# A change to a kernel

A Trainium2 kernel in Tile. Each change is traced through the code before it is run; then its result is given, and at the end why.

## The reference

~~~python
import jax, jax.numpy as jnp
from jax import lax
import numpy as np
D_MODEL = 1024
BATCH = 1
SEQ = 512
DEPTH = 1
D_CONV = D_MODEL // 2
CONV_W = 3
D_RWKV = D_MODEL // 2
HEAD_SIZE = 64
N_HEADS = D_RWKV // HEAD_SIZE
DECAY_LORA = 64
ICLR_LORA = 64
GATE_LORA = 128
GN_EPS = 64e-5
D_FF = 2816
RMS_EPS = 1e-6
COLS_A = 3 * D_CONV
COLS_B = 3 * D_RWKV + DECAY_LORA + ICLR_LORA + GATE_LORA
COLS_G = 2 * D_MODEL
COLS_IN = COLS_A + COLS_B + COLS_G
SPLIT_B = [D_RWKV, 2 * D_RWKV, 3 * D_RWKV, 3 * D_RWKV + DECAY_LORA, 3 * D_RWKV + DECAY_LORA + ICLR_LORA]
kernel_name = "hybrid_shortconv_rwkv7_macaron"
def rms_norm(x, g):
    xf = x.astype(jnp.float32)
    y = xf * lax.rsqrt(jnp.mean(xf * xf, axis=-1, keepdims=True) + RMS_EPS)
    return (y * g.astype(jnp.float32)).astype(x.dtype)
def swiglu(x, w_gate, w_up, w_down):
    return (jax.nn.silu(x @ w_gate) * (x @ w_up)) @ w_down
def token_shift(p):
    return jnp.pad(p, ((0, 0), (1, 0), (0, 0)))[:, :-1]
def causal_dwconv(u, w):
    return lax.conv_general_dilated(
        u, w[:, None, :].astype(u.dtype), window_strides=(1,),
        padding=[(CONV_W - 1, 0)], dimension_numbers=("NWC", "WIO", "NWC"),
        feature_group_count=u.shape[-1])
def wkv7_scan(r, w, k, v, a, b):
    bsz, _, h, n = r.shape
    def step(S, inp):
        r_t, w_t, k_t, v_t, a_t, b_t = inp
        sa = jnp.einsum("bhvk,bhk->bhv", S, a_t)
        S = S * w_t[:, :, None, :] + sa[..., None] * b_t[:, :, None, :] + v_t[..., None] * k_t[:, :, None, :]
        y = jnp.einsum("bhvk,bhk->bhv", S, r_t)
        return S, y
    xs = tuple(jnp.moveaxis(t, 1, 0) for t in (r, w, k, v, a, b))
    S0 = jnp.zeros((bsz, h, n, n), jnp.float32)
    _, ys = lax.scan(step, S0, xs)
    return jnp.moveaxis(ys, 0, 1)
def setup_inputs(seed: int = 0) -> dict:
    key = jax.random.key(seed)
    ks = iter(jax.random.split(key, 40))
    f32 = jnp.float32
    def nrm(shape, scale):
        return jax.random.normal(next(ks), shape, f32) * scale
    def gain(shape):
        return 1.0 + 0.01 * jax.random.normal(next(ks), shape, f32)
    L = DEPTH
    return {
        "x": jax.random.normal(next(ks), (BATCH, SEQ, D_MODEL), f32),
        "ffn1_norm": gain((L, D_MODEL)),
        "ffn1_w_gate": nrm((L, D_MODEL, D_FF), D_MODEL ** -0.5),
        "ffn1_w_up": nrm((L, D_MODEL, D_FF), D_MODEL ** -0.5),
        "ffn1_w_down": nrm((L, D_FF, D_MODEL), D_FF ** -0.5),
        "mix_norm": gain((L, D_MODEL)),
        "w_in": nrm((L, D_MODEL, COLS_IN), D_MODEL ** -0.5),
        "conv_w": nrm((L, CONV_W, D_CONV), CONV_W ** -0.5),
        "w_out_a": nrm((L, D_CONV, D_MODEL), D_CONV ** -0.5),
        "mu_b": jax.random.uniform(next(ks), (L, COLS_B), f32),
        "w0": nrm((L, D_RWKV), 0.5) - 0.5,
        "w_decay_up": nrm((L, DECAY_LORA, D_RWKV), 0.5 * DECAY_LORA ** -0.5),
        "a0": nrm((L, D_RWKV), 0.1),
        "w_iclr_up": nrm((L, ICLR_LORA, D_RWKV), ICLR_LORA ** -0.5),
        "w_gate_up": nrm((L, GATE_LORA, D_RWKV), GATE_LORA ** -0.5),
        "k_k": 0.85 + nrm((L, D_RWKV), 0.05),
        "k_a": 1.0 + nrm((L, D_RWKV), 0.05),
        "r_k": nrm((L, N_HEADS, HEAD_SIZE), 0.1),
        "ln_x_w": gain((L, D_RWKV)),
        "ln_x_b": nrm((L, D_RWKV), 0.01),
        "w_out_b": nrm((L, D_RWKV, D_MODEL), D_RWKV ** -0.5),
        "w_o": nrm((L, D_MODEL, D_MODEL), D_MODEL ** -0.5),
        "ffn2_norm": gain((L, D_MODEL)),
        "ffn2_w_gate": nrm((L, D_MODEL, D_FF), D_MODEL ** -0.5),
        "ffn2_w_up": nrm((L, D_MODEL, D_FF), D_MODEL ** -0.5),
        "ffn2_w_down": nrm((L, D_FF, D_MODEL), D_FF ** -0.5),
        "final_norm": gain((D_MODEL,)),
    }
def token_mixer(h, w_in, conv_w, w_out_a, mu_b, w0, w_decay_up, a0, w_iclr_up,
                w_gate_up, k_k, k_a, r_k, ln_x_w, ln_x_b, w_out_b, w_o):
    bsz, t, _ = h.shape
    f32 = jnp.float32
    p = h @ w_in
    pa, pb, pg = jnp.split(p, [COLS_A, COLS_A + COLS_B], axis=-1)
    b_gate, c_gate, u = jnp.split(pa, 3, axis=-1)
    y_a = (b_gate * causal_dwconv(c_gate * u, conv_w)) @ w_out_a
    pb = pb + (token_shift(pb) - pb) * mu_b
    r, k, v, xw, xa, xg = jnp.split(pb, SPLIT_B, axis=-1)
    w_log = -jax.nn.softplus(-(w0 + jnp.tanh(xw) @ w_decay_up)) - 0.5
    decay = jnp.exp(-jnp.exp(w_log.astype(f32)))
    iclr = jax.nn.sigmoid(a0 + xa @ w_iclr_up)
    g = jax.nn.sigmoid(xg) @ w_gate_up
    def heads(z):
        return z.astype(f32).reshape(bsz, t, N_HEADS, HEAD_SIZE)
    kk = heads(k * k_k)
    kk = kk / jnp.maximum(jnp.sqrt(jnp.sum(kk * kk, axis=-1, keepdims=True)), 1e-12)
    k = k * (1.0 + (iclr - 1.0) * k_a)
    rh, kh, vh, ah = heads(r), heads(k), heads(v), heads(iclr)
    y = wkv7_scan(rh, heads(decay), kh, vh, -kk, kk * ah)
    mu = jnp.mean(y, axis=-1, keepdims=True)
    var = jnp.mean(jnp.square(y - mu), axis=-1, keepdims=True)
    y = (y - mu) * lax.rsqrt(var + GN_EPS)
    y = (y * ln_x_w.astype(f32).reshape(N_HEADS, HEAD_SIZE)
         + ln_x_b.astype(f32).reshape(N_HEADS, HEAD_SIZE))
    y = y + jnp.sum(rh * kh * r_k.astype(f32), axis=-1, keepdims=True) * vh
    y = y.reshape(bsz, t, D_RWKV).astype(h.dtype)
    y_b = (y * g) @ w_out_b
    g_a, g_b = jnp.split(pg, 2, axis=-1)
    merged = jax.nn.sigmoid(g_a) * y_a + jax.nn.sigmoid(g_b) * y_b
    return merged @ w_o
def reference(x, ffn1_norm, ffn1_w_gate, ffn1_w_up, ffn1_w_down, mix_norm, w_in,
              conv_w, w_out_a, mu_b, w0, w_decay_up, a0, w_iclr_up, w_gate_up,
              k_k, k_a, r_k, ln_x_w, ln_x_b, w_out_b, w_o, ffn2_norm,
              ffn2_w_gate, ffn2_w_up, ffn2_w_down, final_norm):
    for l in range(DEPTH):
        x = x + 0.5 * swiglu(rms_norm(x, ffn1_norm[l]), ffn1_w_gate[l], ffn1_w_up[l], ffn1_w_down[l])
        x = x + token_mixer(rms_norm(x, mix_norm[l]), w_in[l], conv_w[l], w_out_a[l], mu_b[l],
                            w0[l], w_decay_up[l], a0[l], w_iclr_up[l], w_gate_up[l],
                            k_k[l], k_a[l], r_k[l], ln_x_w[l], ln_x_b[l], w_out_b[l], w_o[l])
        x = x + 0.5 * swiglu(rms_norm(x, ffn2_norm[l]), ffn2_w_gate[l], ffn2_w_up[l], ffn2_w_down[l])
    return rms_norm(x, final_norm)
_first_inputs = setup_inputs
def setup_inputs(seed=0):
    import zlib
    import numpy as np
    out = dict(_first_inputs(seed))
    spreads = {}
    factors = {'ffn1_norm': 8.0,
     'mix_norm': 5.644,
     'w_decay_up': 27.656,
     'a0': 5.055,
     'k_k': 64.0,
     'k_a': 3.816,
     'ln_x_w': 64.0,
     'ln_x_b': 64.0,
     'ffn2_norm': 64.0,
     'final_norm': 31.304,
     'w0': 8.0}
    for name, (base, spread) in spreads.items():
        noise = np.random.default_rng([zlib.crc32(name.encode()), seed]).standard_normal(out[name].shape)
        drawn = base * np.exp(spread * noise) if base else spread * noise
        out[name] = __import__('jax').numpy.asarray(drawn.astype(out[name].dtype))
    for name, factor in factors.items():
        out[name] = (out[name] * factor).astype(out[name].dtype)
    return out
_narrow_inputs = setup_inputs
def setup_inputs(seed=0):
    out = dict(_narrow_inputs(seed))
    wider = {'k_k': 12.0, 'ln_x_w': 12.0, 'ln_x_b': 12.0, 'ffn2_norm': 4.5, 'final_norm': 6.3}
    for name, times in wider.items():
        mean = out[name].mean()
        out[name] = (mean + times * (out[name] - mean)).astype(out[name].dtype)
    return out
_drawn_inputs = setup_inputs
def setup_inputs(seed=0):
    import zlib
    import numpy as np
    out = dict(_drawn_inputs(seed))
    spreads = {}
    factors = {}
    for name, (base, spread) in spreads.items():
        noise = np.random.default_rng([zlib.crc32(name.encode()), seed]).standard_normal(out[name].shape)
        drawn = base * np.exp(spread * noise) if base else spread * noise
        out[name] = __import__('jax').numpy.asarray(drawn.astype(out[name].dtype))
    for name, factor in factors.items():
        out[name] = (out[name] * factor).astype(out[name].dtype)
    return out
~~~

## The kernel

This version passes the check below. Parts that the changes do not touch are left out, as marked.

~~~python
import heapq
import re
from contextlib import ExitStack
import numpy as np
import concourse.bass as bass
import concourse.tile as tile
from concourse import mybir
from concourse._compat import with_exitstack
F32 = mybir.dt.float32
F32R = mybir.dt.float32r
AF = mybir.ActivationFunctionType
ALU = mybir.AluOpType
P = 128
S = 512
D = 1024
KT = D // P
DFF = 2816
FT = DFF // P
FJ = FT // 2
KH = KT // 2
HS = 64
NP = 4
NH = 8
NQ = S // P
CH = 64
NC = S // CH
# ... lines 27 to 33 stand in the diff
MIXER = steps("low", 1) + steps("key", 1) + steps("conv", 1) + steps("key", NP, 1) + steps("inv", 1) + steps("conv", NP, 1)
MIXER += steps("rec", NP) + steps("val", NP) + steps("lg", 1) + steps("pair", 2) + steps("ga", 2) + steps("pair", NP, 2)
MIXER += steps("ga", KT, 2) + steps("gb", KT)
UP = (0, 1, 5, 4, 6, 7, 3)
UP_ORDER = [(j, b) for j in range(EARLY) for b in UP[:2]] + [(j, b) for j in range(EARLY) for b in UP[2:]]
UP_ORDER += [(j, b) for j in range(EARLY, FJ) for b in UP]
DOWN_ORDER = (0, 2, 5, 4, 6, 3, 7)
VEC = {}
_o = 0
for _n, _c in (("ffn1_norm", 8), ("mu_b", 14), ("conv_w", 12), ("w0", 4), ("a0", 4),
               ("k_k", 4), ("k_a", 4), ("r_k", 4), ("ln_x_w", 4), ("ln_x_b", 4)):
    VEC[_n] = _o
    _o += _c
NVEC = _o
CST = {"ident": 0, "blk": 128, "strict": 256, "incl": 320, "scan": 384}
NCST = 384 + S
HC = NC // 2
class Part:
# ... lines 52 to 56 left out
    def keyed(self, key):
        return Part(self.tile, self.steps, self.arr, key)
    def keys(self):
        return self.key if isinstance(self.key, list) else [self.key]
    def meets(self, k):
        return k is None or self.key is None or k in self.keys()
    def bitcast(self, dt):
        return Part(self.tile, self.steps + (lambda ap: ap.bitcast(dt),), self.arr, self.key)
# ... lines 65 to 68 left out
    def rearrange(self, pat, **ax):
        left, right = [[g.strip("()").split() for g in re.findall(r"\([^)]*\)|\S+", side)] for side in pat.split("->")]
        dims = {}
        for g, n in zip(left, self.arr.shape):
            known = int(np.prod([ax.get(d, 1) for d in g]))
            for d in g:
                dims[d] = ax.get(d, n // known)
        flat = [d for g in left for d in g]
        a = self.arr.reshape([dims[d] for d in flat]).transpose([flat.index(d) for g in right for d in g])
        a = a.reshape([int(np.prod([dims[d] for d in g])) for g in right])
# ... lines 79 to 87 left out
class Slot:
    def __init__(self, pool, shape, dt, tag, name):
        self.pool, self.shape, self.dt, self.tag, self.name = pool, tuple(shape), dt, tag, name
        self.users, self.state, self.made, self.place, self.held = [], {}, None, None, {}
        self.psum, self.dram = tag == "ps", tag == "dram"
    def real(self):
        if self.made is None:
            self.made = self.pool.tile(list(self.shape), self.dt, tag=f"{self.tag}{self.place}" if self.place is not None else self.name, name=self.name)
        return self.made
TABLES = {AF.Silu: "silu", AF.Sigmoid: "sigmoid", AF.Tanh: "sigmoid", AF.Exp: "exp", AF.Sqrt: "sqrt"}
class Op:
    __slots__ = ("i", "ways", "deps", "outs", "left", "ready", "table", "end", "eng", "start", "port")
class Plan:
# ... lines 101 to 103 left out
    def spare(self, tag, ahead):
        return max([n for d, n in self.SPARE.get(tag, ()) if ahead > d], default=0)
# ... lines 106 to 115 left out
    def cost(eng, method, kw, out, parts):
        n = max([out.free] + [p.free for p in parts]) if eng != "PE" else out.free
# ... lines 118 to 126 left out
        if eng == "ACT":
            aps = sum(isinstance(kw.get(k), Part) for k in ("scale", "bias", "accum_out"))
            return (50 if parts and parts[0].tile.psum else 95) + n / 1.2 + 93 * aps
        if eng == "DVE":
            if method == "reciprocal":
                return 70 + 6.25 * n
            if method == "tensor_scalar" or (method == "tensor_copy" and not parts[0].tile.psum):
# ... lines 134 to 142 left out
    def add(self, ways, out, parts, extra=(), table=None):
        op = Op()
        op.port = sum(isinstance(p.tile, Slot) and not p.tile.psum and not p.tile.dram and p.free > 1 for p in parts)
        op.i, op.ways, op.table, op.outs = len(self.ops), ways, table, []
# ... lines 147 to 175 left out
    def order(self):
# ... lines 177 to 198 left out
        front, now, done = 0, 0.0, 0
# ... lines 200 to 316 left out
class Recorder:
# ... lines 318 to 320 left out
    def __getattr__(self, method):
        def record(*args, **kw):
# ... lines 323 to 326 left out
            out = kw.get("out", kw.get("ap"))
            extra = [kw["accum_out"]] if "accum_out" in kw else []
            parts = [v for k, v in kw.items() if isinstance(v, Part) and k not in ("out", "ap", "accum_out")]
            if method == "matmul" and not kw["start"]:
                parts.append(out)
            ways = {}
            for e in self.names:
                m = {"copy": "copy" if e == "ACT" else "tensor_copy"}.get(method, method)
# ... lines 335 to 344 left out
                some = out if isinstance(out, Part) else parts[0]
                ways[e] = (self.plan.cost(e, m, kw, some, parts), emit, size)
            if not isinstance(out, Part):
                hold = parts[0]
                return self.plan.add(ways, hold.keyed("dram"), parts, extra)
            return self.plan.add(ways, out, parts, extra, TABLES.get(kw.get("func")))
        return record
@with_exitstack
def layer_kernel(ctx: ExitStack, tc: tile.TileContext, xT, x, vecs, cst, gu1, dn1, win, wout, wo, gu2, dn2, lora, gateup, gmix, gff2, gfin, out):
    nc = tc.nc
    plan = Plan(tc, {"t2k": 61, "xh": 1, "xl": 1, "raw": 4, "whi": 4, "wlo": 4, "inv": 2, "ps": 8})
    V, A, G, T, Q = (Recorder(plan, e) for e in ("DVE", "ACT", "POOL", "PE", "SP"))
    VG = Recorder(plan, "DVE", "POOL")
# ... lines 358 to 360 left out
    wp = ctx.enter_context(tc.tile_pool(name="wp", bufs=1))
# ... lines 362 to 365 left out
    def t2k(name, shape=None, dt=F32):
        return Part(Slot(big, shape or [P, S], dt, "t2k", name))
    def wide(name):
        return Part(Slot(big, [P, S + 8], F32, "t2k", name))
    def psum(name="ps", shape=None):
        return Part(Slot(psp, shape or [P, S], F32, "ps", name))
# ... lines 372 to 380 left out
    one = fixed("one", [P, P])
# ... lines 382 to 385 left out
    scanm = cs[:, CST["scan"]:CST["scan"] + S]
    def mask4(which, rows):
        m = cs[rows, CST[which]:CST[which] + CH]
# ... lines 389 to 391 left out
    Q.dma_start(out=vec, in_=vecs)
    V.memset(eps_r, RMS_EPS)
    V.memset(eps_g, GN_EPS)
    V.tensor_scalar(out=omu, in0=vec[:, VEC["mu_b"]:VEC["mu_b"] + 14], scalar1=-1.0, scalar2=1.0, op0=ALU.mult, op1=ALU.add)
    G.memset(one, 1.0)
    warm = fixed("warm", [P, 1])
    A.activation(out=warm, in_=eps_r, func=AF.Identity)
    ps = psum("ps_warm")
    for _ in range(9):
        T.matmul(ps[:, 0:P], lhsT=one, rhs=one, start=True, stop=True)
    V.tensor_copy(out=ones_r, in_=one)
    V.tensor_scalar(out=oka, in0=vec[:, VEC["k_a"]:VEC["k_a"] + NP], scalar1=-1.0, scalar2=1.0, op0=ALU.mult, op1=ALU.add)
    stream = []
    def transfer(to, of, add):
        return lambda: G.dma_start(out=to, in_=of, max_dma_last_dim=8192, **({"accum_op": ALU.add} if add else {}))
    queue = []
    TURN = (0, 1, 2, 3, 4, 5, 9, 13)
    def staggered(groups):
        slots = [(8 * i + t, op) for i, g in enumerate(groups) for t, op in zip(TURN, g)]
        queue.extend(op for _, op in sorted(slots, key=lambda x: x[0]))
    def up_sums(name, w):
        got, groups = {}, []
        for j0 in range(0, FJ, 2):
            groups.append([])
            n = min(2, FJ - j0)
            f1, f2, f3, f4 = fs = [Part(Slot(dram, [n, P, D], F32, "dram", f"{name}{f}_{j0}")) for f in range(4)]
            for to, of, add in ((f1, 2, 0), (f3, 0, 0), (f2, 0, 0), (f4, 1, 0), (f1, 3, 1), (f3, 2, 1), (f2, f1, 1), (f4, f2, 1)):
                src = w[j0:j0 + n, of] if isinstance(of, int) else of
                groups[-1].append(transfer(to.rearrange("j p d -> p j d"), src.rearrange("j p d -> p j d"), add))
            for j in range(n):
                for f in range(4):
# ... lines 423 to 433 stand in the diff
                groups[-1].append(transfer(to, w[of, :, js] if isinstance(of, int) else of, add))
            for j in range(j0, j0 + n, 2):
                for f in range(4):
                    got[f, j] = fs[f][:, (j - j0) * S:min(j - j0 + 2, n) * S]
        staggered(groups)
        return got
# ... lines 440 to 451 stand in the diff
    def step_sums(n=1):
        for _ in range(n):
            nxt = next(summing, None)
            if nxt:
                at = len(plan.ops) - 1
                nxt().deps.add(at)
    for ft in range(FT):
        for gu in range(2):
            stream.append((gu1[ft, :, gu * D:(gu + 1) * D], D))
    down_stream(dn1, downs1)
    takes = {"low": lambda i: [24], "key": lambda i: [16 + i], "rec": lambda i: [12 + i], "val": lambda i: [20 + i], "lg": lambda i: [25],
             "conv": lambda i: [4 + i, 8 + i, i], "gb": lambda i: [34 + i]}
    for what, i in MIXER:
        if what == "ga":
            stream.append((win[26 + i], D))
            stream.append((wout[0, i // 2, :, (i % 2) * S:(i % 2 + 1) * S], S))
        else:
            for ct in takes.get(what, lambda i: [])(i):
# ... lines 470 to 477 stand in the diff
    pos = [0, 0]
    lo_eng = [V]
    def make(n, parts=1):
        new = []
        for src, w in stream[len(made):n]:
            raw = Part(Slot(wp, [P, D], F32, "raw", "raw"))
            hi = Part(Slot(wp, [P, D], F32R, "whi", "whi"))
            lo = Part(Slot(wp, [P, D], F32R, "wlo", "wlo"))
            new.append((src, w, raw, hi, lo))
            made.append((hi, lo))
        for i in range(parts):
            for src, w, raw, hi, lo in new:
                js = slice(i * w // parts, (i + 1) * w // parts)
                key = i if parts > 1 else None
                Q.dma_start(out=raw[:, js].keyed(key), in_=src[:, js])
                A.copy(out=hi[:, js].keyed(key), in_=raw[:, js].keyed(key))
                lo_eng[0].tensor_tensor(out=lo[:, js].keyed(key), in0=raw[:, js].keyed(key), in1=hi[:, js].keyed(key).bitcast(F32),
                                        op=ALU.subtract)
                yield
    def weights(ahead=2):
        i = pos[0]
        pos[0] += 1
        for _ in make(i + 1 + ahead):
            pass
        w = made[i]
        made[i] = None
        return w
    def mm3(ps, w, x, wsl, xsl, start, stop):
        whi, wlo = (t.keyed(wsl.start // (2 * P)) for t in w)
        xhi, xlo = x
        T.matmul(ps, lhsT=whi[:, wsl], rhs=xhi[:, xsl], start=start, stop=False)
        T.matmul(ps, lhsT=whi[:, wsl], rhs=xlo[:, xsl], start=False, stop=False)
        T.matmul(ps, lhsT=wlo[:, wsl], rhs=xhi[:, xsl], start=False, stop=stop)
    ALL = slice(0, S)
    def sl(i):
        return slice(i * P, (i + 1) * P)
    def operand():
        return Part(Slot(wp, [P, KT, S], F32R, "xh", "xh")), Part(Slot(wp, [P, KT, S], F32R, "xl", "xl"))
    def scaled(x_t, gcol, xg, kt):
        hi, lo = (t[:, kt].keyed(kt) for t in xg)
        A.activation(out=hi, in_=x_t, func=AF.Identity, scale=gcol)
        V.scalar_tensor_tensor(out=lo, in0=x_t, scalar=gcol, in1=hi.bitcast(F32), op0=ALU.mult, op1=ALU.subtract)
    def squares(x_t, acc, first):
        if first:
            A.activation(out=acc, in_=x_t, func=AF.Square)
        else:
            sq = t2k("sq")
            A.activation(out=sq, in_=x_t, func=AF.Square)
            G.tensor_tensor(out=acc, in0=acc, in1=sq, op=ALU.add)
    def split(t):
        hi = t2k("hi", dt=F32R)
        lo = t2k("lo", dt=F32R)
        AV.copy(out=hi, in_=t)
        VG.tensor_tensor(out=lo, in0=t, in1=hi.bitcast(F32), op=ALU.subtract)
        return hi, lo
    def total(mat, t):
        hi, lo = split(t)
        ps = psum("ps_sum")
        T.matmul(ps, lhsT=mat, rhs=hi, start=True, stop=False)
        T.matmul(ps, lhsT=mat, rhs=lo, start=False, stop=True)
        return ps
    def norm_rstd(acc):
        ps = total(ones_r, acc)
        rt = t2k("root")
        A.activation(out=rt, in_=ps, func=AF.Sqrt, scale=1.0 / D, bias=eps_r)
        rs = t2k("rstd")
        V.reciprocal(out=rs, in_=rt)
        return rs
    H = 2 * P
    def half_parts(t, half, eng):
        to = t2k("hp", [P, 2, 2 * P], F32R)
        src = t[:, half * H:half * H + H].keyed(half)
        A.copy(out=to[:, 0].keyed(0), in_=src)
        eng.tensor_tensor(out=to[:, 1].keyed(1), in0=src, in1=to[:, 0].keyed(0).bitcast(F32), op=ALU.subtract)
        return to[:, 0].keyed(0), to[:, 1].keyed(1)
    def gated(pair, rs):
        gg = t2k("gg")
        uu = t2k("uu")
        V.tensor_tensor(out=gg, in0=pair[0], in1=rs, op=ALU.mult)
        A.activation(out=gg, in_=gg, func=AF.Silu)
        V.tensor_tensor(out=uu, in0=pair[1], in1=rs, op=ALU.mult)
        V.tensor_tensor(out=gg, in0=gg, in1=uu, op=ALU.mult)
        return gg
    def ffn_up_raw(xg, xs, acc):
        hs, parts = [], []
        for ft in range(FT):
            pair = [psum("ps_gu") for _ in range(2)]
            ws = []
            for gu in range(2):
                ws.append(weights(2 if ft else 2 - gu))
                for kt in range(KT if ft else 0):
                    mm3(pair[gu], ws[gu], [t[:, kt].keyed(kt) for t in xg], sl(kt), ALL, kt == 0, kt == KT - 1)
            for kt in range(0 if ft else KT):
                for gu in range(2):
                    mm3(pair[gu], ws[gu], [t[:, kt].keyed(kt) for t in xg], sl(kt), ALL, kt == 0, kt == KT - 1)
            if ft == 0:
                for kt in range(KT):
                    squares(xs[kt], acc, kt == 0)
                rs = norm_rstd(acc)
            hs.append(gated(pair, rs))
            parts.append(half_parts(hs[-1], 0, G))
            if ft > 1:
                step_sums(2 if ft % 4 == 2 else 1)
        return list(zip(hs[::2], hs[1::2])), list(zip(parts[::2], parts[1::2]))
    SPLITS = 3
    split_left = [0]
    def channels(xg, ps, w):
        cols = [(0, NQ)]
        if split_left[0]:
            split_left[0] -= 1
            cols = [(0, 2), (2, NQ)]
        for a, b in cols:
            cs_ = slice(a * P, b * P)
            for kt in range(KT):
                x = [t[:, kt].keyed([(q, kt // 4) for q in range(a, b)]) for t in xg]
                mm3(ps[:, cs_], w, x, sl(kt), cs_, kt == 0, kt == KT - 1)
    def rstd_of(name, x3):
        ss = fixed(name, [P, 2])
        for hf in range(2):
            sq = t2k("sq")
            A.activation(out=sq, in_=x3[hf], func=AF.Square, accum_out=ss[:, hf:hf + 1].keyed(hf))
        V.tensor_tensor(out=ss[:, 0:1], in0=ss[:, 0:1], in1=ss[:, 1:2], op=ALU.add)
        A.activation(out=ss[:, 0:1], in_=ss[:, 0:1], func=AF.Sqrt, scale=1.0 / D, bias=eps_r)
        V.reciprocal(out=ss[:, 0:1], in_=ss[:, 0:1])
        return ss[:, 0:1]
    def renorm(name, q, x3, gain, xg, also=None):
        r_ = rstd_of(f"{name}{q}", x3)
        for hf in range(2):
            xn = t2k("xn")
            V.scalar_tensor_tensor(out=xn, in0=x3[hf], scalar=r_, in1=gain[hf], op0=ALU.mult, op1=ALU.mult)
            ps = psum("ps_xt").rearrange("p (k t) -> p k t", t=P)
            for j in range(4):
                T.transpose(out=ps[:, j], in_=xn[:, sl(j)], identity=ident)
            if also:
                also(q, hf, ps)
                if q >= 2 and hf == 0:
                    continue
# ... lines 615 to 641 stand in the diff
            t = t2k(name)
            Q.dma_start(out=t, in_=src[:, hf * S:(hf + 1) * S])
            out_.append(t)
        return out_
    def halve(t, form, q):
        for ks, hi, lo in form:
            hi, lo = (x[:, :, sl(q)].keyed((q, "t")) for x in (hi, lo))
            part = t.rearrange("p (k t) -> p k t", t=P)[:, ks]
            A.copy(out=hi, in_=part)
            V.tensor_tensor(out=lo, in0=part, in1=hi.bitcast(F32), op=ALU.subtract)
    def token_sums(xg):
        def tiles(i):
            whole = slice(0, KH)
            if i == 0:
                return [(whole, *(t[:, 0:KH, 2 * P:S] for t in xg))]
            if i == 1:
                return [(whole, *(Part(Slot(inv, [P, KH, 2 * P], F32R, "inv", f"tf{i}{part}")) for part in "hl"))]
            return [(slice(2 * k, 2 * k + 2), *(t2k(f"tf{i}{part}", [P, 2, 2 * P], F32R) for part in "hl")) for k in range(2)]
        forms = [tiles(i) for i in range(4)]
        kept, rest = {}, []
        def take(q, hf, ps):
            flat = ps.rearrange("p k t -> p (k t)")
            if q < 2:
                t = t2k("xt")
                A.copy(out=t, in_=flat)
# ... lines 667 to 669 left out
            if hf == 0:
                t1 = t2k("t1")
                V.tensor_tensor(out=t1, in0=kept[q, 0], in1=flat, op=ALU.subtract)
# ... lines 673 to 675 left out
            V.scalar_tensor_tensor(out=t2, in0=flat, scalar=-1.0, in1=kept[q], op0=ALU.mult, op1=ALU.subtract)
            rest.append(t2)
            if q == 1:
                for r in range(2):
                    halve(rest[r], forms[1], r)
        def later():
            for r in range(2):
                halve(kept[r], forms[0], r)
            for i in range(2):
                for r in range(2):
                    t = t2k("t34")
                    V.scalar_tensor_tensor(out=t, in0=rest[r], scalar=-1.0, in1=kept[r, i], op0=ALU.mult, op1=ALU.subtract)
                    halve(t, forms[2 + i], r)
        return forms, take, later
    def block(ps, w, gu, x, start):
        half = slice(gu * H, gu * H + H)
        for k in range(KH):
            to = ps if start and k == 0 and gu == 0 else ps.keyed(gu)
            wsl = slice(gu * S + k * P, gu * S + (k + 1) * P)
            whi, wlo = w
            xhi, xlo = x(k)
            T.matmul(to[:, half], lhsT=whi[:, wsl], rhs=xhi, start=start and k == 0 and gu == 0, stop=False, skip_group_check=True)
            T.matmul(ps[:, half].keyed(gu), lhsT=whi[:, wsl], rhs=xlo, start=False, stop=False, skip_group_check=True)
            T.matmul(ps[:, half].keyed(gu), lhsT=wlo[:, wsl], rhs=xhi, start=False, stop=k == KH - 1, skip_group_check=True)
    def ffn_up(xg, forms, later):
        def plain(kb, tb):
            return lambda k: [t[:, kb * KH + k, tb * H:tb * H + H].keyed([(2 * tb, kb), (2 * tb + 1, kb)]) for t in xg]
        def formed(i):
            def at(k):
                for ks, hi, lo in forms[i]:
                    if ks.start <= k < ks.stop:
                        return [t[:, k - ks.start].keyed([(0, "t"), (1, "t")]) for t in (hi, lo)]
            return at
        reads = {0: plain(0, 0), 1: plain(1, 0), 5: formed(1), 6: formed(2), 4: formed(0), 3: formed(3), 7: plain(1, 1)}
        at = {}
        hs, parts = [], []
        for j, b in UP_ORDER:
# ... lines 713 to 716 left out
            name = {1: "ps_wc", 4: "ps_ww", 7: "ps_ww"}.get(b, "ps_wx")
            if name not in now:
                now[name] = psum(name)
            w = weights()
# ... lines 721 to 725 left out
            if b in (0, 5, 4):
                t = t2k("wq")
                A.copy(out=t, in_=now[name])
                now[b] = [t[:, gu * H:gu * H + H] for gu in range(2)]
            elif b in (1, 6, 7):
                to, half, with_ = {1: (top, 0, 0), 6: (low_, 1, 4), 7: (top, 1, 5)}[b]
                for gu in range(2):
                    V.tensor_tensor(out=to[gu][:, half * H:half * H + H].keyed(half), in0=ps[gu], in1=now[with_][gu], op=ALU.add)
            else:
                A.activation(out=low_[0][:, 0:H].keyed(0), in_=ps[0], func=AF.Silu, scale=-1.0)
                A.copy(out=low_[1][:, 0:H].keyed(0), in_=ps[1])
                A.activation(out=low_[0][:, H:S].keyed(1), in_=low_[0][:, H:S].keyed(1), func=AF.Silu, scale=-1.0)
                V.scalar_tensor_tensor(out=low_[0], in0=low_[0], scalar=-1.0, in1=low_[1], op0=ALU.mult, op1=ALU.mult)
            if b == 7:
                A.activation(out=top[0], in_=top[0], func=AF.Silu)
                V.tensor_tensor(out=top[0], in0=top[0], in1=top[1], op=ALU.mult)
            if b == 3:
                hs.append((top[0], low_[0]))
# ... lines 744 to 750 stand in the diff
            (ha, hb) = hs[j]
            return [t[:, h * H:h * H + H].keyed(h) for t in (ha, hb) for h in range(2)]
        def form(j, b):
            a, c, bb, d = quarters(j)
            if b == 5:
                V.tensor_tensor(out=c, in0=d, in1=c, op=ALU.subtract)
                V.scalar_tensor_tensor(out=a, in0=c, scalar=-1.0, in1=a, op0=ALU.mult, op1=ALU.subtract)
                return half_parts(hs[j][0], 0, VG)
            if b == 4:
                return half_parts(hs[j][0], 1, VG)
            if b == 6:
                t = t2k("e3")
                V.scalar_tensor_tensor(out=t[:, 0:H].keyed(0), in0=a, scalar=-1.0, in1=d, op0=ALU.mult, op1=ALU.subtract)
                return half_parts(t, 0, VG)
            if b == 3:
                V.scalar_tensor_tensor(out=bb, in0=a, scalar=-1.0, in1=bb, op0=ALU.mult, op1=ALU.subtract)
                return half_parts(hs[j][1], 0, VG)
# ... lines 768 to 778 stand in the diff
                hhi, hlo = x[j]
                whi, wlo = w
                js = slice(j % 2 * S, j % 2 * S + S)
# ... lines 782 to 799 stand in the diff
                if ends:
                    done(r + (0 if b == 3 else 2))
    xs, xg = [], operand()
    first = make(2, KT // 2)
    for kt in range(KT):
        x_t = t2k(f"x{kt}")
        Q.dma_start(out=x_t, in_=xT[kt])
        xs.append(x_t)
        for _ in range(0 if kt % 2 else 2):
            next(first)
        scaled(x_t, col("ffn1_norm", kt), xg, kt)
    acc = t2k("acc")
    hs, parts = ffn_up_raw(xg, xs, acc)
    Q.dma_start(out=cs, in_=cst)
    V.tensor_copy(out=blk_r, in_=blk)
    gain = halves("gmix", gmix)
    res = []
    for q in range(NQ):
        res.append([])
        for hf in range(2):
            t_ = t2k("xr")
            Q.dma_start(out=t_, in_=x[q * P:(q + 1) * P, hf * S:(hf + 1) * S])
            res[q].append(t_)
    xg = operand()
    x1d = Part(Slot(dram, [2 * NQ, P, S], F32, "dram", "x1d"))
    def first_done(q):
        for hf in range(2):
            Q.dma_start(out=x1d.keyed(2 * q + hf)[2 * q + hf], in_=res[q][hf])
        renorm("sa", q, res[q], gain, xg)
    ffn_down(hs, parts, res, first_done)
    lo_eng[0] = V
    lw = t2k("lw")
    Q.dma_start(out=lw, in_=lora)
    gw = t2k("gw")
    Q.dma_start(out=gw, in_=gateup)
    split_left[0] = SPLITS
    def project():
        w = weights()
        ps = psum("ps_in")
        channels(xg, ps, w)
        step_sums()
        return ps
    def shifted(i, name):
        ps = project()
        o = t2k(name)
        A.activation(out=o, in_=ps, func=AF.Identity, scale=omu[:, i:i + 1])
        V.scalar_tensor_tensor(out=o[:, 1:S], in0=ps[:, 0:S - 1], scalar=col("mu_b", i), in1=o[:, 1:S], op0=ALU.mult, op1=ALU.add)
# ... lines 847 to 857 left out
    def low(_):
        ld = shifted(12, "ld")
        A.activation(out=ld[0:HS], in_=ld[0:HS], func=AF.Tanh)
        wl, xl = split(lw), split(ld)
        rows = (slice(0, HS), slice(HS, P))
        for p in range(NP):
            pp = [psum("ps_lora") for _ in rows]
            for i, j in ((0, 0), (0, 1), (1, 0)):
                for ps, r in zip(pp, rows):
                    T.matmul(ps, lhsT=wl[i][r, sl(p)], rhs=xl[j][r], start=i + j == 0, stop=i == 1)
            for ps, to, name, bias in zip(pp, (sig_w, iclr), ("sigw", "iclr"), ("w0", "a0")):
# ... lines 869 to 871 left out
        for p in range(NP):
            c_ = t2k("cum")
            V.tensor_tensor_scan(out=c_, data0=scanm, data1=sig_w[p], initial=0.0, op0=ALU.mult, op1=ALU.add)
            l_ = wide("lam").rearrange("p (c t) -> p c t", t=CH + 1)
            V.memset(l_[:, :, 0:1], 1.0)
            A.activation(out=l_[:, :, 1:CH + 1], in_=ch3(c_), func=AF.Exp, scale=-DECAY_C)
# ... lines 878 to 880 left out
            A.activation(out=i_, in_=c_, func=AF.Exp, scale=DECAY_C)
            ilam.append(i_)
    def removal_key(p):
        k_ = shifted(4 + p, "k")
        kk = t2k("kk")
        A.activation(out=kk, in_=k_, func=AF.Identity, scale=col("k_k", p))
        sq = t2k("sq")
        A.activation(out=sq, in_=k_, func=AF.Square, scale=col("k_k", p))
        ps = total(blk_r, sq)
        rt = t2k("root")
        A.activation(out=rt, in_=ps, func=AF.Sqrt)
        V.tensor_scalar(out=rt, in0=rt, scalar1=1e-12, scalar2=None, op0=ALU.max)
        V.reciprocal(out=rt, in_=rt)
        V.tensor_tensor(out=kk, in0=kk, in1=rt, op=ALU.mult)
        ar.append([t2k("ar", [P, 2, HC, CH]) for _ in range(2)])
        bk.append([t2k("bk", [P, HC, 2, CH]) for _ in range(2)])
        b_ = t2k("bh")
        G.tensor_tensor(out=b_, in0=iclr[p], in1=ilam[p], op=ALU.mult)
        for hf in range(2):
# ... lines 900 to 902 left out
        A.activation(out=iclr[p], in_=iclr[p], func=AF.Identity, scale=col("k_a", p), bias=oka[:, p:p + 1])
        G.tensor_tensor(out=k_, in0=k_, in1=iclr[p], op=ALU.mult)
        for hf in range(2):
# ... lines 906 to 926 left out
        V.transpose(out=ln.rearrange("p i j -> p (i j)"), in_=dg.rearrange("p s t -> p t s"))
# ... lines 928 to 938 left out
        V.transpose(out=uo.rearrange("p s i -> p i s"), in_=wi)
        un = Part(Slot(wp, [P, 32, 32], F32, "raw", "un"))
        V.transpose(out=un.rearrange("p s j -> p j s"), in_=wi.rearrange("p i j -> p j i"))
# ... lines 942 to 970 left out
        V.scalar_tensor_tensor(out=bf[p], in0=r_, scalar=col("r_k", p), in1=bf[p], op0=ALU.mult, op1=ALU.mult)
        for hf in range(2):
# ... lines 973 to 976 left out
        ps = total(blk_r, bf[p])
        V.tensor_tensor(out=bf[p], in0=ps, in1=v_, op=ALU.mult)
# ... lines 979 to 981 left out
        A.activation(out=lg, in_=lg, func=AF.Sigmoid)
        lgs.extend((split(gw), split(lg)))
    def pair(p):
# ... lines 985 to 989 left out
        ps = psum("ps_x").rearrange("p (q c) -> p q c", c=P)
# ... lines 991 to 995 left out
        ps = psum("ps_x").rearrange("p (q c) -> p q c", c=P)
# ... lines 997 to 999 left out
        V.tensor_reduce(out=mean, in_=ps.rearrange("p q (e v) -> p q e v", v=HS), axis=mybir.AxisListType.X, op=ALU.add)
        V.tensor_scalar(out=mean, in0=mean, scalar1=1.0 / HS, scalar2=None, op0=ALU.mult)
        for hf in range(2):
# ... lines 1003 to 1008 left out
        for hf in range(2):
# ... lines 1010 to 1019 left out
        for e in range(2):
            for c in range(NC):
                hf, j = c // HC, c % HC
                T.matmul(pk[CH * (c % 2):CH * (c % 2) + CH, e, c // 2, :], lhsT=tak[hf][hi_h, e, j, :].keyed(e),
                         rhs=xx[e][hf][hi_h, j, cols_[1 - e]].keyed(f"v{c % 2}"), start=True, stop=True)
        for e in range(2):
            A.copy(out=rhs[e][:, :, cols_[1 - e]].keyed("v"), in_=pk[:, e])
        for hf in range(2):
            ps = psum("ps_x").rearrange("p (q c) -> p q c", c=P)
            for j in range(HC):
                T.transpose(out=ps[:, j], in_=bk[p][hf][:, j].rearrange("p i t -> p (i t)"), identity=ident)
            for e in range(2):
                AV.copy(out=rr[e][hf][:, :, CH:P].keyed("k"), in_=ps[:, :, cols_[e]])
        for e in range(2):
            h = 2 * p + e
            kr, vr = cols_[e], cols_[1 - e]
            pq = psum("ps_pq").rearrange("p (q x) -> p q x", x=P)
            for q in range(NQ):
                T.matmul(pq[:, q, :], lhsT=ubd[h][:, q, :], rhs=rhs[e][:, q, :], start=True, stop=True)
            for hf in range(2):
                for c in range(2):
                    AV.copy(out=xx[e][hf][lo_h, c:HC:2, :].keyed(f"p{c}"), in_=pq[CH * c:CH * c + CH, 2 * hf:2 * hf + 2, :])
            fe[h] = []
            for hf in range(2):
                ps = psum("ps_f").rearrange("p (c x) -> p c x", x=P)
                for j in range(HC):
                    T.matmul(ps[:, j, :], lhsT=xx[e][hf][:, j, :], rhs=rr[e][hf][:, j, :], start=True, stop=True)
                f_ = t2k("fe", [P, HC, P])
                V.tensor_tensor(out=f_[kr, :, 0:CH].keyed("f"), in0=ps[kr, :, 0:CH], in1=ar[p][hf][kr, 1], op=ALU.add)
                V.tensor_tensor(out=f_[kr, :, CH:P].keyed("e"), in0=ps[kr, :, CH:P],
                                in1=ident[kr, kr].unsqueeze(1).broadcast_to([HS, HC, HS]), op=ALU.add)
                A.copy(out=f_[vr].keyed("v"), in_=ps[vr])
# ... lines 1052 to 1056 left out
        for c in range(NC - 1):
            for e in range(2):
                h = 2 * p + e
                kr = slice(HS * e, HS * e + HS)
                ps = psum("ps_s")
                T.matmul(ps[kr, 0:HS], lhsT=fe[h][c // HC][:, c % HC, CH:P], rhs=si[h][:, c, :].keyed(c), start=True, stop=True)
                A.activation(out=si[h][kr, c + 1, :].keyed(c + 1), in_=ps[kr, 0:HS], func=AF.Copy, scale=lamc[kr, p, c:c + 1])
        ps = psum("ps_y")
        for c in range(NC):
            for e in range(2):
                h = 2 * p + e
                T.matmul(ps[cols_[e], c * CH:c * CH + CH], lhsT=si[h][:, c, :].keyed(c), rhs=fe[h][c // HC][:, c % HC, 0:CH],
                         start=True, stop=True)
        sq = t2k("sq")
        A.activation(out=sq, in_=ps, func=AF.Square)
        y_ = t2k("y")
        V.tensor_copy(out=y_, in_=ps)
        pv = total(blk_r, sq)
        rt = t2k("root")
        A.activation(out=rt, in_=pv, func=AF.Sqrt, scale=1.0 / HS, bias=eps_g)
        V.reciprocal(out=rt, in_=rt)
        V.tensor_tensor(out=y_, in0=y_, in1=rt, op=ALU.mult)
        A.activation(out=y_, in_=y_, func=AF.Identity, scale=col("ln_x_w", p), bias=col("ln_x_b", p))
        V.tensor_tensor(out=y_, in0=y_, in1=bon[p], op=ALU.add)
        ps = psum("ps_g")
        mm3(ps, lgs[0], lgs[1], sl(p), ALL, True, True)
        V.tensor_tensor(out=y_, in0=y_, in1=ps, op=ALU.mult)
        ys.append(split(y_))
    def conv(p):
        ps = project()
        c_ = t2k("c")
        A.copy(out=c_, in_=ps)
        ps = project()
        cu = wide("cu")
        V.memset(cu[:, 0:2], 0.0)
        V.tensor_tensor(out=cu[:, 2:S + 2], in0=ps, in1=c_, op=ALU.mult)
        ps = project()
        o_ = t2k("conv")
        A.activation(out=o_, in_=cu[:, 0:S], func=AF.Identity, scale=col("conv_w", p))
        V.scalar_tensor_tensor(out=o_, in0=cu[:, 1:S + 1], scalar=col("conv_w", 4 + p), in1=o_, op0=ALU.mult, op1=ALU.add)
        V.scalar_tensor_tensor(out=o_, in0=cu[:, 2:S + 2], scalar=col("conv_w", 8 + p), in1=o_, op0=ALU.mult, op1=ALU.add)
        V.tensor_tensor(out=o_, in0=o_, in1=ps, op=ALU.mult)
        hi = t2k("chi", dt=F32R)
        lo = t2k("clo", dt=F32R)
        A.copy(out=hi, in_=o_)
        G.tensor_tensor(out=lo, in0=o_, in1=hi.bitcast(F32), op=ALU.subtract)
        cv.append((hi, lo))
    def gate(name):
        ps = project()
        g_ = t2k(name)
        A.activation(out=g_, in_=ps, func=AF.Sigmoid)
        return g_
    def gate_a(dt):
        g_ = gate("ga")
        w = weights()
        ps = psum("ps_oa")
        for kt in range(4):
            mm3(ps, w, cv[kt], sl(kt), ALL, kt == 0, kt == 3)
        V.tensor_tensor(out=g_, in0=g_, in1=ps, op=ALU.mult)
        ma.append(g_)
    def gate_b(dt):
        mb.append(gate("gb"))
    does = {"low": low, "key": removal_key, "inv": inverse, "rec": receptance, "val": value, "lg": gate_low, "pair": pair, "conv": conv,
            "ga": gate_a, "gb": gate_b}
# ... lines 1121 to 1127 stand in the diff
            w = weights()
        ps = psum("ps_ob")
        for kt in range(4):
            mm3(ps, w, ys[kt], sl((dt % 2) * 4 + kt), ALL, kt == 0, kt == 3)
# ... lines 1132 to 1142 stand in the diff
    for q in range(NQ):
        res.append([])
        for hf in range(2):
            t_ = t2k("x2")
            Q.dma_start(out=t_, in_=x1d.keyed(2 * q + hf)[2 * q + hf])
            res[q].append(t_)
# ... lines 1149 to 1161 stand in the diff
    for q in range(NQ):
        res.append([])
        for hf in range(2):
            t_ = t2k("x3")
            Q.dma_start(out=t_, in_=x2d.keyed(2 * q + hf)[2 * q + hf])
            res[q].append(t_)
    def last(q):
        og = []
        for hf in range(2):
            o_ = t2k("o")
            V.tensor_tensor(out=o_, in0=res[q][hf], in1=gain[hf], op=ALU.mult)
            og.append(o_)
        r_ = rstd_of(f"sc{q}", res[q])
        A.activation(out=og[0], in_=og[0], func=AF.Copy, scale=r_)
        V.tensor_scalar(out=og[1], in0=og[1], scalar1=r_, scalar2=None, op0=ALU.mult)
        for hf in range(2):
            Q.dma_start(out=out[q * P:(q + 1) * P, hf * S:(hf + 1) * S], in_=og[hf])
    ffn_down(hs, parts, res, last)
    plan.issue()
def _layout(np, inp):
# ... lines 1182 to 1184 left out
    o["xT"] = f["x"][0].T.reshape(KT, P, S)
    o["x"] = f["x"][0]
    def cols(v):
        return v.reshape(-1, P).T
    o["vecs"] = np.concatenate([cols(w["ffn1_norm"]), cols(w["mu_b"]), cols(w["conv_w"]),
                                cols(w["w0"]), cols(w["a0"]), cols(w["k_k"]), cols(w["k_a"]), cols(w["r_k"]),
                                cols(w["ln_x_w"]), cols(w["ln_x_b"])], axis=1)
    i = np.arange(P)
    row, cl = i[:, None], i[None, :]
    same = row // CH == cl // CH
    blocks = [row == cl, same, (row % CH < cl)[:, :CH], (row % CH <= cl)[:, :CH],
              np.broadcast_to((np.arange(S) % CH != 0)[None, :], (P, S))]
    o["cst"] = np.concatenate([np.broadcast_to(b, (P, b.shape[1])) for b in blocks], axis=1).astype(np.float32)
    def gu(g, u):
        s = np.stack([g, u])
        return s.reshape(2, KT, P, FT, P).transpose(3, 2, 0, 1, 4).reshape(FT, P, 2 * D)
    o["gu1"] = gu(w["ffn1_w_gate"], w["ffn1_w_up"])
# ... lines 1202 to 1208 stand in the diff
        o["dn" + n] = w[f"ffn{n}_w_down"].reshape(FJ, 2, P, 2, S).transpose(1, 3, 2, 0, 4).reshape(4, P, FJ * S)
    o["lora"] = np.concatenate([w["w_decay_up"], w["w_iclr_up"]], axis=0)
    o["gateup"] = w["w_gate_up"]
    for n, g in (("gmix", w["mix_norm"]), ("gff2", w["ffn2_norm"]), ("gfin", f["final_norm"])):
        o[n] = np.broadcast_to(g[None, :], (P, D))
    return {k: np.ascontiguousarray(v) for k, v in o.items()}
_INS = ["xT", "x", "vecs", "cst", "gu1", "dn1", "win", "wout", "wo", "gu2", "dn2", "lora", "gateup", "gmix", "gff2", "gfin"]
def kernel(**inputs):
    import numpy as _np
    import concourse.bacc as _bacc
    from concourse.bass_utils import run_bass_kernel_spmd as _run
    nc = _bacc.Bacc("TRN2", target_bir_lowering=False, num_devices=1, dynamic_dma_scratch_size=1024)
# ... lines 1221 to 1226 left out
    args.append(nc.dram_tensor("out_0_dram", (S, D), F32, kind="ExternalOutput").ap())
# ... lines 1228 to 1231 left out
    return got.reshape(1, S, D)
~~~

## The check

Each version is built for the chip and then run in the instruction-level simulator with its race detector on. The run must end, and the outputs must be finite and agree with the reference within bounds. A version can fail by a data race, a semaphore race, a deadlock, NaN or inf, wrong values, a read of memory that it has not written, or a refusal by the build. The simulator fills memory that was never written with NaN and refuses most reads of bytes that still belong to an earlier tile. Tile gives a tile its slot at its first write; tiles of one tag take their slots in the order in which the code first writes them, while other ready work may be reordered; a deadlock over slots is found when the kernel is built. The race detector takes semaphore waits and drains, with what follows from them, as order. Queue order serves between TensorE's matmuls and transposes, except in the row-tile case below; on another engine it does not order a compute instruction's write after an earlier compute instruction's read, whatever the distance. It also counts as data races, when nothing orders them, two engines on one PSUM bank and 32-partition quadrant, reads included; two matmuls from different row tiles of one tiling mode into one bank and quadrant; and two Pool instructions in which different Q7 cores both read or both write the same 16 partitions, the cores being counted from each operand's start partition. A wait on an engine's compute instruction covers its earlier compute instructions. Most reads of SBUF or PSUM bytes last written under another tensor's name are refused, padding included.

## Change 1, to the kernel above

~~~diff
--- before.py
+++ after.py
@@ -27,7 +27,6 @@
 RMS_EPS = 1e-6
 GN_EPS = 64e-5
 DECAY_C = 0.6065306597126334
-TAIL = 3
 EARLY = 3
 def steps(what, n, first=0):
     return [(what, i) for i in range(first, n)]
@@ -423,11 +422,11 @@
                     got[f, j0 + j] = fs[f][j]
         staggered(groups)
         return got
-    def down_sums(name, w):
+    def down_sums(name, w, nj=FJ):
         got, groups = {}, []
-        for j0 in range(0, FJ, 4):
+        for j0 in range(0, nj, 4):
             groups.append([])
-            n = min(4, FJ - j0)
+            n = min(4, nj - j0)
             js = slice(j0 * S, (j0 + n) * S)
             f1, f2, f3, f4 = fs = [Part(Slot(dram, [P, n * S], F32, "dram", f"{name}{f}_{j0}")) for f in range(4)]
             for to, of, add in ((f1, 0, 0), (f3, 3, 0), (f2, 0, 0), (f4, 2, 0), (f1, 1, 1), (f3, 1, 1), (f2, f3, 1), (f4, f2, 1)):
@@ -440,12 +439,13 @@
     def up_stream(w, ups):
         for j, b in UP_ORDER:
             stream.append((w[j, b] if b < 4 else ups[b - 4, j], D))
-    def down_stream(w, downs):
+    def down_stream(w, downs, nj=FJ):
         for b in DOWN_ORDER:
-            for j in range(0, FJ, 2):
-                n = min(2, FJ - j) * S
+            for j in range(0, nj, 2):
+                n = min(2, nj - j) * S
                 stream.append((w[b, :, j * S:j * S + n] if b < 4 else downs[b - 4, j], n))
     downs1 = down_sums("d1s", dn1)
+    outs = down_sums("os", wo, KH)
     ups2 = up_sums("us", gu2)
     downs2 = down_sums("ds", dn2)
     summing = iter(queue)
@@ -470,8 +470,7 @@
                 stream.append((win[ct], D))
     for d2 in range(KT // 2):
         stream.append((wout[1, d2], D))
-    for kt in range(KT):
-        stream.append((wo[kt], D))
+    down_stream(wo, outs, KH)
     up_stream(gu2, ups2)
     down_stream(dn2, downs2)
     made = []
@@ -615,27 +614,6 @@
             hi, lo = (t[:, 4 * hf:4 * hf + 4, sl(q)].keyed((q, hf)) for t in xg)
             A.copy(out=hi, in_=ps)
             V.tensor_tensor(out=lo, in0=ps, in1=hi.bitcast(F32), op=ALU.subtract)
-    def rows(hs, done):
-        n = len(hs)
-        accs = [[psum("ps_o") for _ in range(2)] for _ in range(NQ)]
-        def one_row(ft, q, w, halves):
-            hhi, hlo = hs[ft]
-            whi, wlo = w
-            for lh, r, k in ((hhi, whi, 0), (hhi, wlo, 1), (hlo, whi, 2)):
-                for hf in halves:
-                    T.matmul(accs[q][hf], lhsT=lh[:, sl(q)], rhs=r[:, hf * S:(hf + 1) * S],
-                             start=ft == 0 and k == 0, stop=ft == n - 1 and k == 2)
-        for ft in range(n - TAIL):
-            w = weights()
-            for q in range(NQ):
-                one_row(ft, q, w, (0, 1))
-            step_sums()
-        tail = [weights(0) for ft in range(n - TAIL, n)]
-        for q in range(NQ):
-            for hf in range(2):
-                for i in range(TAIL):
-                    one_row(n - TAIL + i, q, tail[i], (hf,))
-            done(q, accs[q])
     def halves(name, src):
         out_ = []
         for hf in range(2):
@@ -744,7 +722,9 @@
                 parts.append([half_parts(t, 0, G) for t in hs[-1]])
                 step_sums()
         return hs, parts
-    def ffn_down(hs, parts, res, done):
+    def ffn_down(hs, parts, res, done, scale=0.5):
+        nj = len(hs)
+        nt = 2 + nj % 2
         banks = {n: [psum(n) for _ in range(2)] for n in ("ps_dx", "ps_dv", "ps_dw")}
         forms = {0: [a for a, b in parts], 2: [b for a, b in parts]}
         def quarters(j):
@@ -768,11 +748,11 @@
             return half_parts(hs[j][1], 1, VG)
         def onto(q, hf, ps, sign):
             x = res[q][hf]
-            V.scalar_tensor_tensor(out=x, in0=ps, scalar=0.5 * sign, in1=x, op0=ALU.mult, op1=ALU.add)
+            V.scalar_tensor_tensor(out=x, in0=ps, scalar=scale * sign, in1=x, op0=ALU.mult, op1=ALU.add)
         adds = {0: [(0, 0, 1)], 2: [(0, 0, 1)], 5: [(0, 1, -1)], 4: [(2, 1, -1)], 6: [(2, 1, -1)], 3: [(0, 1, -1)], 7: [(2, 0, 1)]}
         for b in DOWN_ORDER:
             ps = banks[{2: "ps_dv", 4: "ps_dw", 3: "ps_dw"}.get(b, "ps_dx")]
-            x = forms.get(b) or [None] * FJ
+            x = forms.get(b) or [None] * nj
             def one(j, w, rs):
                 if x[j] is None:
                     x[j] = form(j, b)
@@ -782,18 +762,18 @@
                 for r in rs:
                     for k, (lh, rh) in enumerate(((hhi, whi), (hhi, wlo), (hlo, whi))):
                         T.matmul(ps[r], lhsT=lh[:, sl(r)], rhs=rh[:, js], start=b in (0, 2, 4) and j == 0 and k == 0,
-                                 stop=j == FJ - 1 and k == 2, skip_group_check=True)
+                                 stop=j == nj - 1 and k == 2, skip_group_check=True)
             ends = b in (3, 7)
-            for j in range(FJ - TAIL if ends else FJ):
+            for j in range(nj - nt if ends else nj):
                 if j % 2 == 0:
                     w = weights()
                 one(j, w, range(2))
             step_sums()
             if ends:
-                tail = [weights() for _ in range(2)]
+                tail = [weights() for _ in range(0, nt, 2)]
                 for r in range(2):
-                    for j in range(FJ - TAIL, FJ):
-                        one(j, tail[(j - FJ + TAIL) // 2], [r])
+                    for j in range(nj - nt, nj):
+                        one(j, tail[(j - nj + nt) // 2], [r])
             for r in range(2):
                 for q, hf, sign in adds[b]:
                     onto(q + r, hf, ps[r], sign)
@@ -1121,7 +1101,7 @@
     for what, i in MIXER:
         does[what](i)
         if what == "pair":
-            step_sums(2)
+            step_sums(4)
     ms = []
     for dt in range(KT):
         if dt % 2 == 0:
@@ -1132,11 +1112,7 @@
         m_ = t2k("m")
         V.tensor_tensor(out=m_, in0=ps, in1=mb[dt], op=ALU.mult)
         V.tensor_tensor(out=m_, in0=m_, in1=ma[dt], op=ALU.add)
-        hi = t2k("mhi", dt=F32R)
-        lo = t2k("mlo", dt=F32R)
-        A.copy(out=hi, in_=m_)
-        V.tensor_tensor(out=lo, in0=m_, in1=hi.bitcast(F32), op=ALU.subtract)
-        ms.append((hi, lo))
+        ms.append(m_)
     lo_eng[0] = V
     gain = halves("gff2", gff2)
     res = []
@@ -1149,13 +1125,12 @@
     xg = operand()
     x2d = Part(Slot(dram, [2 * NQ, P, S], F32, "dram", "x2d"))
     forms, take, later = token_sums(xg)
-    def mixed(q, ps):
-        for hf in range(2):
-            x2 = res[q][hf]
-            V.tensor_tensor(out=x2, in0=ps[hf], in1=x2, op=ALU.add)
-            Q.dma_start(out=x2d.keyed(2 * q + hf)[2 * q + hf], in_=x2)
+    def mixed(q):
+        for hf in range(2):
+            Q.dma_start(out=x2d.keyed(2 * q + hf)[2 * q + hf], in_=res[q][hf])
         renorm("sb", q, res[q], gain, xg, take)
-    rows(ms, mixed)
+    ms = list(zip(ms[::2], ms[1::2]))
+    ffn_down(ms, [[half_parts(t, 0, VG) for t in two] for two in ms], res, mixed, 1.0)
     hs, parts = ffn_up(xg, forms, later)
     gain = halves("gfin", gfin)
     res = []
@@ -1202,7 +1177,7 @@
     o["win"] = w["w_in"].reshape(KT, P, 42, P).transpose(2, 1, 0, 3).reshape(42, P, D)
     wab = np.stack([w["w_out_a"], w["w_out_b"]])
     o["wout"] = wab.reshape(2, 4, P, 4, 2, P).transpose(0, 3, 2, 4, 1, 5).reshape(2, 4, P, D)
-    o["wo"] = w["w_o"].reshape(KT, P, D)
+    o["wo"] = w["w_o"].reshape(KH, 2, P, 2, S).transpose(1, 3, 2, 0, 4).reshape(4, P, KH * S)
     g2 = np.stack([w["ffn2_w_gate"], w["ffn2_w_up"]]).reshape(2, 2, KH, P, FJ, 2, P)
     o["gu2"] = g2.transpose(4, 5, 1, 3, 0, 2, 6).reshape(FJ, 4, P, D)
     for n in "12":
~~~

### Trace

1. Hunks in order.
 - `TAIL` is removed.
 - `down_sums` and `down_stream` gain `nj=FJ`. A new `outs = down_sums("os", wo, KH)` sits between `downs1` and `ups2`, adding four DRAM tiles and 8 queue entries.
 - The stream holds `down_stream(wo, outs, KH)` in place of 8 `wo[kt]` entries.
 - `rows`, with its 8 `ps_o` banks, goes.
 - `ffn_down` takes `scale` and computes `nj` and `nt`. `onto` uses `scale`, and the stop flags and tails use `nj` and `nt`.
 - `step_sums(2)` becomes `step_sums(4)` after each pair.
 - `mhi` and `mlo` are dropped, and `ms` keeps `m_`.
 - `mixed(q)` only stores and renorms. `ffn_down` is called with `1.0`.
 - `o["wo"]` becomes [4, P, 2048].

2. Is anything still using a removed name? The printed users of `TAIL` were `rows` and `ffn_down`; `rows` is removed and `ffn_down` is rewritten. `rows` inside `low` is a local tuple, and in `mask4` it is a parameter. Closed, as far as the printed lines show.

3. Layout. `w_o` is 1024x1024, and `reshape(KH, 2, P, 2, S)` is 4·2·128·2·512, the same count. After `transpose(1, 3, 2, 0, 4)`, index b = 2·parity + output half, row p, column j·512 + n. The feature is 256j + 128·parity + p. `ms = list(zip(ms[::2], ms[1::2]))` gives pair j = (m_2j, m_2j+1), with features 256j.. and 256j+128... These agree, and the form is the one `dn` has with FJ replaced by KH.

4. `down_sums` for nj = 4: there is one trip, j0 = 0, n = 4, js = 0:2048, tiles [P, 2048]. `got[f, 0]` is columns 0:1024 and `got[f, 2]` is 1024:2048. `down_stream` asks for `downs[b - 4, j]` with j = 0, 2 and n = 1024, so both keys exist. The names `os0_0`..`os3_0` collide with none printed. Each accumulate follows a copy into the same tile: TURN orders f1, f3, f2, f4, then f1+=, f3+=, f2+=f3, f4+=f2. The Trainium skill warns that an accumulating DMA needs the earlier DMA's semaphore. Both sides name the same recorded Parts, so Tile places the wait.

5. Are the sums recorded before they are read?
 - The queue is 24 (`downs1`) + 8 (`outs`) + 48 (`ups2`: 6 groups of 8) + 24 (`downs2`) = 104.
 - `ffn_up_raw` has ft 2..21, which is 20 calls plus one extra at 2, 6, 10, 14, 18 = 25, so `downs1` is complete before the first `ffn_down`.
 - That `ffn_down` steps once per b, 7, giving 32 = 24 + 8. `outs` is complete before the mixer starts.
 - `project` runs 1 + 4 + 12 + 4 + 4 + 1 + 8 + 8 = 42 times, giving 74. Four pairs at 4 give 90, so `ups2` (ends at 80) is complete before the wo phase.
 - The new `ffn_down` adds 7, giving 97. `ffn_up` adds one per finished j, 11, giving 108, at least 104.
 - `downs2` is therefore complete before its b = 5 chunks are prefetched in the last `ffn_down`.
 The counts hold without the last spare four.

6. Do the weight calls match the stream for nj = 4? `nt` = 2 + 0 = 2. For b = 0, 2, 5, 4, 6, j = 0, 2 take two weights each, matching two entries. For b = 3, 7, `range(2)` takes one at j = 0, and the tail `range(0, 2, 2)` takes one. j = 2, 3 index (j-4+2)//2 = 0, and js = j%2·512. That makes 14 entries and 14 calls.
 For nj = 11, nt = 3: j = 0..7 take 4, the tail takes 2, six in all. j = 8, 9, 10 index 0, 0, 1. Unchanged from before.

7. Accumulation flags. `start` is at b in (0, 2, 4), j = 0, k = 0, per bank `ps[r]`. b = 5, 6, 7 continue on `ps_dx`, and b = 3 on `ps_dw`. Each matmul writes a whole [P, 512] bank, so, as the Trainium skill's PSUM page states for `first_mm`, the clear touches only that bank and no second group shares it. A vector read of `ps[r]` by `onto` and the next matmul on the bank meet on one Part, and `record` adds `out` as a read when `start` is false, so both are ordered.

8. Is the block algebra right for these operands? `hs[j]` = (ha, hb), split by token half, is what `ffn_up_raw` delivers with no sign change. `parts[j]` = [half_parts(ha, 0), half_parts(hb, 0)], unpacked by `for a, b in parts`. `form` edits quarters c, a, bb in place. `m_` has no later reader outside this call, and b = 0 and 2 use the already copied `hp` tiles. The first FFN uses the same weight sums and the same `adds` table. `scale` is 1.0 here, and the default 0.5 keeps the other two calls.

9. Residual finality. `mixed(0)` and `mixed(1)` follow b = 3: tokens 0, 1 received b = 0, 2 on half 0 and b = 5, 3 on half 1. Tokens 2, 3 receive 4 and 6 on half 1 and 7 on half 0, then `done(r + 2)`. The call order is q = 0, 1, 2, 3, which `take` expects (`kept` at q < 2, then `rest`). The store to `x2d` reads the `res` tiles after `onto` wrote them, under the same name, and the later reads use the same key. The closure's `res` is rebound to x3 only after this `ffn_down` returns.

10. Slots. PSUM: `ffn_down` names 6 banks, so at least two of 8 remain for `ps_xt`, as in the first `ffn_down` with `first_done`. `t2k`: the old phase kept 16 hi/lo tiles. The new one holds 8 `m_`, up to 8 `hp` from the start, then 4 for each formed pass plus the short-lived `e3`. With 8 residuals, 2 gains and roughly a dozen kept token tiles, the total stays well below 61. In the ms loop, 8 ys + 8 ma + 8 mb with m replacing ma/mb is less than before. The scheduler's body is left out, but the order in the code is feasible.

11. Operand legality. `half_parts(t, 0, VG)` reads only SBUF, so Pool may take the subtraction. Outputs are F32R tiles [P, 2, 256], 2 KiB in a `t2k` slot. `lh[:, sl(r)]` with r = 0, 1 stays within 256. The matmul pairs F32R with F32R, with N = 512 in one bank.

12. Accuracy: could the sum form lose too much on `w_o`? The splits into hi and lo keep three products, the sums combine at most four weight blocks, and K is 1024 against 2816 in the FFN that already uses it. An error of a few fp32 roundings is expected.

13. Weighing: no fault is met. The riskiest access is the prefetch of `outs` through `down_stream(wo, outs, KH)`. It is closed by the one step per b in the first `ffn_down`, which brings the count to exactly 32 before the mixer. Residual doubt lies in the unseen scheduler's slot choices. The forecast is a pass.

Verdict before the run: it passes the check (chance of passing: 85 in 100).

### Result

The version passed the check. It also gave the right result on a Trainium2 chip.

## Why change 1 passed

A near version gave wrong values:

~~~text
output 0 (1, 512, 1024): relative error 6.539e-01 (under 2e-2 is asked for); farthest at (0, 6, 750): -48.8254280090332 for 77.61798858642578
~~~

From that version to this one:

~~~diff
--- before.py
+++ after.py
@@ -1102,5 +1102,5 @@
         does[what](i)
         if what == "pair":
-            step_sums(2)
+            step_sums(4)
     ms = []
     for dt in range(KT):
~~~

The tight place is the number of summing DMAs recorded before a weight load reads their result. Program order decides: `step_sums` records one queue entry per count, and a load recorded before the accumulate reads the unfinished sum, legally ordered.

The queue holds 24 + 8 + 48 + 24 = 104 entries, the 8 being the new `outs`. Up to the last `ffn_down` the calls give 25 + 7 in the first FFN, 42 in `project`, 4 pairs times 4, 7 for `wo` and 11 in `ffn_up`: 108. All sums are recorded.

With `step_sums(2)` the count is 100. The last `ffn_down` steps after b = 0 and b = 2, reaching 102. Entry 103, by `TURN`, is `(f2, f3, 1)` of the group at j0 = 8. So b = 5 loads `downs[1, 8]` and `downs[1, 10]` with only block 0 copied, a finite wrong operand. Its `adds` entry `(0, 1, -1)` lands on tokens 0 to 255, half 1. The message's farthest point, token 6, column 750, lies there. Entries 102 and 104 come before b = 6 and b = 7 need them.

The kernel before the change had 96 entries and, with pairs at 2, 98 steps: 32 + 42 + 8 + 5 + 11. The rule comes from the code.

The trace in hindsight. The forecast was right. Step 5 decided it: 108 steps against 104 queue entries, which recounts exactly. Step 13 singled out the `outs` prefetch as riskiest, but those eight entries are recorded before the mixer, long ahead of their readers; the near run shows that the result which the pair count puts at risk was `downs2`, 108 steps against 104 entries before the last `ffn_down`, which step 5 had counted without calling it the main risk. Step 10 rested partly on an unadded slot estimate and on the left-out scheduler; the pass settles that doubt for this version, as it does the accuracy question of step 12.

To carry over. When a change adds entries to a queue that is drained by counted calls spread through the code, recount entries and calls up to each reader of every later result, not only the new one, since a shortfall that leaves out only an accumulate shows as finite wrong values and not as a race.
